# A change to a kernel

A Trainium2 kernel in raw Bass. Each change is traced through the code before it is run; then its result is given, and at the end why.

## The inputs

From the reference program:

~~~python
D_MODEL = 1024
BATCH = 1
SEQ = 256
DEPTH = 2
D_MIX = D_MODEL
GLA_WIDTH = D_MODEL // 4
N_GLA_HEADS = 4
GLA_DV = GLA_WIDTH // N_GLA_HEADS
GLA_DK = GLA_DV // 2
GLA_Q = N_GLA_HEADS * GLA_DK
GLA_V = N_GLA_HEADS * GLA_DV
GLA_RANK = 16
GATE_TEMP = 16.0
GLA_CHUNK = 64
DIFF_WIDTH = D_MODEL // 2
DIFF_DQK = 64
N_DIFF_HEADS = DIFF_WIDTH // (2 * DIFF_DQK)
DIFF_DV = 2 * DIFF_DQK
DIFF_QK = N_DIFF_HEADS * 2 * DIFF_DQK
DIFF_V = N_DIFF_HEADS * DIFF_DV
Q_BLOCK = 128
NUM_BUCKETS = 32
MAX_DISTANCE = 128
CONV_CH = D_MODEL // 4
CONV_K = 31
D_FF = 2816
PLE_DIM = 256
NORM_EPS = 1e-6
IN_SPLIT_SIZES = (GLA_Q, GLA_Q, GLA_V, GLA_V, GLA_RANK, GLA_RANK,
                  DIFF_QK, DIFF_QK, DIFF_V, CONV_CH, CONV_CH)
D_IN = GLA_Q * 2 + GLA_V * 2 + GLA_RANK * 2 + DIFF_QK * 2 + DIFF_V + CONV_CH * 2
kernel_name = "hybrid_gla_diffattn_conformer_encoder"
_drawn_inputs = setup_inputs
def setup_inputs(seed: int = 0) -> dict:
    key = jax.random.key(seed)
    ks = iter(jax.random.split(key, 40))
    def nrm(shape, scale):
        return jax.random.normal(next(ks), shape, jnp.float32) * scale
    def gain(shape):
        return 1.0 + 0.1 * jax.random.normal(next(ks), shape, jnp.float32)
    L = DEPTH
    return {
        "x": nrm((BATCH, SEQ, D_MODEL), 1.0),
        "p": nrm((DEPTH, BATCH, SEQ, PLE_DIM), 1.0),
        "ffn1_norm": gain((L, D_MODEL)),
        "ffn1_w_gate": nrm((L, D_MODEL, D_FF), D_MODEL ** -0.5),
        "ffn1_w_up": nrm((L, D_MODEL, D_FF), D_MODEL ** -0.5),
        "ffn1_w_down": nrm((L, D_FF, D_MODEL), D_FF ** -0.5),
        "mix_norm": gain((L, D_MODEL)),
        "w_in": nrm((L, D_MODEL, D_IN), D_MODEL ** -0.5),
        "w_out": nrm((L, D_MIX, D_MODEL), D_MIX ** -0.5),
        "gla_gk_up_f": nrm((L, GLA_RANK, GLA_Q), GLA_RANK ** -0.5),
        "gla_gk_bias_f": nrm((L, GLA_Q), 0.1),
        "gla_gk_up_b": nrm((L, GLA_RANK, GLA_Q), GLA_RANK ** -0.5),
        "gla_gk_bias_b": nrm((L, GLA_Q), 0.1),
        "gla_out_norm": gain((L, GLA_DV)),
        "diff_q_norm": gain((L, DIFF_DQK)),
        "diff_k_norm": gain((L, DIFF_DQK)),
        "diff_lambda": nrm((L, 4, DIFF_DQK), 0.1),
        "diff_out_norm": gain((L, DIFF_DV)),
        "rel_bias": nrm((NUM_BUCKETS, N_DIFF_HEADS, 2), 0.5),
        "conv_dw_w": nrm((L, CONV_K, CONV_CH), CONV_K ** -0.5),
        "conv_dw_b": nrm((L, CONV_CH), 0.02),
        "conv_norm_g": gain((L, CONV_CH)),
        "conv_norm_b": nrm((L, CONV_CH), 0.02),
        "ffn2_norm": gain((L, D_MODEL)),
        "ffn2_w_gate": nrm((L, D_MODEL, D_FF), D_MODEL ** -0.5),
        "ffn2_w_up": nrm((L, D_MODEL, D_FF), D_MODEL ** -0.5),
        "ffn2_w_down": nrm((L, D_FF, D_MODEL), D_FF ** -0.5),
        "ple_norm": gain((L, D_MODEL)),
        "ple_w_gate": nrm((L, D_MODEL, D_MODEL), D_MODEL ** -0.5),
        "ple_w_proj": nrm((L, PLE_DIM, D_MODEL), PLE_DIM ** -0.5),
    }
def setup_inputs(seed=0):
    import zlib
    import numpy as np
    out = dict(_drawn_inputs(seed))
    spreads = {}
    factors = {'gla_gk_bias_f': 6.095,
     'gla_gk_bias_b': 6.301,
     'conv_dw_b': 4.321,
     'conv_norm_b': 7.814,
     'ple_norm': 2.776}
    for name, (base, spread) in spreads.items():
        noise = np.random.default_rng([zlib.crc32(name.encode()), seed]).standard_normal(out[name].shape)
        drawn = base * np.exp(spread * noise) if base else spread * noise
        out[name] = __import__('jax').numpy.asarray(drawn.astype(out[name].dtype))
    for name, factor in factors.items():
        out[name] = (out[name] * factor).astype(out[name].dtype)
    return out
~~~

## The kernel

This version passes the check below. Parts that the changes do not touch are left out, as marked.

~~~python
from contextlib import ExitStack
import numpy as np
import concourse.bass as bass
from concourse import mybir
P = 128
DEPTH, SEQ, D = 2, 256, 1024
D_FF, D_IN, PLE_DIM = 2816, 2848, 256
TOKS = SEQ // P
KD = D // P
HEADS, DK, DV, CHUNK = 4, 32, 64, 64
DIFF_DQK, DIFF_DV = 64, 128
CONV_K, CONV_PAD = 31, 15
BUCKETS, MAX_DISTANCE = 32, 128
EPS = 1e-6
C_Q, C_K, C_V, C_O, C_LOW, C_DQ, C_DK, C_DV, C_CA, C_CG = 0, 128, 256, 512, 768, 800, 1312, 1824, 2336, 2592
GROUPS = [(C_CA, 512), (C_DQ, 512), (C_DK, 512), (C_DQ // 2, C_DQ // 2), (C_Q, C_DQ // 2), (C_DV, 512)]
S_CW, S_CB, S_CG, S_CBETA = 0, 62, 64, 66
S_GBF, S_GBB, S_GGLA, S_GQ, S_GK, S_GDIFF, S_ONE_LAM, S_LAM, S_LP, S_UP = 68, 69, 70, 71, 72, 73, 74, 75, 76, 332
S_N = 588
K_ID, K_ONE, K_EPS, K_ONE1, K_N = 0, 128, 256, 257, 258
M_BM, M_RST, M_TRI, M_N = 0, 256, 768, 1280
I_HOT, I_REL, I_N = 0, 512, 520
REL_N = 2 * SEQ - 1
WIN = P + SEQ
RING = 3
CHUNKS = D_FF // 256
DOWN = [3, 3, 3, 3, 3, 3, 4]
U_FFN = (0, 52)
U_IN, U_OUT, U_PP, U_PG = 36, 48, 88, 89
UNITS = 93
F_NORM = (0, 15, 22, 37, 41)
F_HT = (4, 26)
F_Y = 19
FILLS = 41
ACT_STEPS = 2
DVE_STEPS = 37
TAPS_AT = [5, 2, 4, 3, 1, 3, 2, 1, 1, 2]
TAPS_PE = (5, 2)
def trunk(nc, x, pt, gains, small, consts, masks, rel, w_gate, w_up, w_down, w_in, w_out, ple_gate, ple_proj, out,
          steps=None):
    f32, f32r, u32 = mybir.dt.float32, mybir.dt.float32r, mybir.dt.uint32
    ALU, ACT, AX = mybir.AluOpType, mybir.ActivationFunctionType, mybir.AxisListType
    act_steps, dve_steps = steps or (ACT_STEPS, DVE_STEPS)
    counted = {}
    scratch = nc.dram_tensor("rel_scratch", (8, P, 512), f32, kind="Internal")
    at = [16512]
    def place(name, shape, dt=f32, offset=None):
        n = 4 * int(np.prod(shape[1:]))
        n += -n % 32
        if offset is None:
            offset = at[0]
            at[0] += n
        return nc.alloc_sbuf_tensor_at(name, shape, dt, offset=offset)
    raw = [place(f"raw{i}", [P, 2048]) for i in range(RING)]
    whi = [place(f"whi{i}", [P, 2048], f32r) for i in range(RING)]
    wlo = [place(f"wlo{i}", [P, 2048], f32r) for i in range(RING)]
    X = place("X", [P, TOKS, D])
# ... lines 58 to 62 left out
    HT = [place(f"HT{s}", [P, D_FF // P, SEQ], f32r) for s in ("hi", "lo")]
    XS = place("XS", [P, TOKS, 512])
    ACC = XS
    SQ = place("SQ", [P, TOKS, 512])
    h_at = at[0]
    H = place("H", [P, 3, TOKS, 256])
    SG = place("SG", [P, TOKS, 256])
    GB = place("GB", [P, D])
    PT = place("PT", [P, 2, SEQ])
    PTS = [place(f"PT{s}", [P, 2, SEQ], f32r) for s in ("hi", "lo")]
    SM = place("SM", [P, S_N])
    CN = place("CN", [P, K_N])
    CM = place("CM", [P, M_N])
    wb_at = at[0]
    WB = place("WB", [P, 8, WIN])
    U = place("U", [P, 2, SEQ + 2 * CONV_PAD])
    STAT = place("STAT", [P, 128])
    assert at[0] <= 229344, at[0]
    PJ = place("PJ", [P, TOKS, D_IN], offset=ht_at)
    g_at = ht_at + 4 * TOKS * D_IN
    QK = place("QK", [P, 2, SEQ], offset=g_at)
    B = place("B", [P, 2, SEQ], offset=g_at + 2048)
    GA = place("GA", [P, 2, SEQ], offset=g_at + 2 * 2048)
    EP = place("EP", [P, 2, SEQ], offset=g_at + 3 * 2048)
    EN = place("EN", [P, 2, SEQ], offset=g_at + 4 * 2048)
    KET = place("KET", [P, 4, P], offset=g_at + 5 * 2048)
    LOW = place("LOW", [32, SEQ], offset=g_at + 6 * 2048)
    ST = place("ST", [P, 2, 3, 256], offset=g_at + 6 * 2048 + 1024)
    TG = place("TG", [P, 2, 256], offset=g_at + 6 * 2048 + 1024 + 6144)
    assert g_at + 6 * 2048 + 1024 + 6144 + 2048 <= ht_at + 2 * 4 * (D_FF // P) * SEQ
    VR = place("VR", [P, SEQ], offset=g_at + 4 * 2048)[:]
    AS = [place(f"AS{h}", [P, 512], offset=a0_at + 2048 * h) for h in range(4)]
    YC = place("YC", [P, 2, SEQ], offset=a0_at + 8192)
    DIAG = [place("DIAG0", [P, 2 * TAPS_PE[0], P], offset=g_at), place("DIAG1", [P, 2 * TAPS_PE[1], P], offset=a0_at + 10240)]
    assert TAPS_PE[0] <= 6 and TAPS_PE[1] <= 6 and sum(TAPS_AT) + sum(TAPS_PE) == CONV_K
    QT, KT = (place(n, [P, 4, SEQ], offset=a1_at + 8192 * i) for i, n in enumerate(("QT", "KT")))
    WT = [place(f"WT{i}", [P, 512], offset=a1_at + 8192 * i + 4096) for i in (0, 1)]
    SP = place("SP", [P, 2, 4, SEQ], offset=h_at)
    ON = place("ON", [BUCKETS, I_N], offset=wb_at)
    RT = place("RT", [8, 512], offset=wb_at + 4096)
    ident = CN[:, K_ID:K_ID + P]
    SS = STAT[:, 0:4]
    MS = STAT[:, 4:6]
    RS = STAT[:, 6:8]
    TT = STAT[:, 8:16]
    DC = STAT[:, 16:24]
    QS = STAT[:, 24:40]
    KS = STAT[:, 40:56]
    MX = STAT[:, 56:60]
    NX = STAT[:, 60:64]
    SUMS = STAT[:, 64:80]
    RC = STAT[:, 80:96]
    CF = STAT[:, 96:98]
    NLAM = STAT[:, 98:99]
    LE = STAT[:, 99:101]
    YS = STAT[:, 104:112]
    ZS = STAT[:, 112:120]
    LD = STAT[:, 120:122]
    bank = [nc.alloc_psum_tensor(f"bank{i}", [P, 512], f32) for i in range(8)]
    with ExitStack() as ctx:
        class Signal:
            def __init__(self, name, per_layer, primed=0):
                self.sem = ctx.enter_context(nc.semaphore(name))
                self.per_layer, self.primed = per_layer, primed
            def at(self, layer, n):
                return layer * self.per_layer + (self.primed + n)
        passed = {e: ctx.enter_context(nc.semaphore(f"passed_{e}")) for e in ("sp", "pool", "dve")}
        raw_ready = [Signal(f"raw_ready{i}", 32 * (UNITS // RING)) for i in range(RING)]
        hi_ready = Signal("hi_ready", UNITS)
        lo_ready = Signal("lo_ready", UNITS, RING)
        w_used = Signal("w_used", UNITS, RING)
        x_loaded = ctx.enter_context(nc.semaphore("x_loaded"))
        gain_rest_loaded = ctx.enter_context(nc.semaphore("gain_rest_loaded"))
        x_rest_loaded = ctx.enter_context(nc.semaphore("x_rest_loaded"))
        const_loaded = ctx.enter_context(nc.semaphore("const_loaded"))
        once_loaded = ctx.enter_context(nc.semaphore("once_loaded"))
        rel_stored = ctx.enter_context(nc.semaphore("rel_stored"))
        rel_loaded = ctx.enter_context(nc.semaphore("rel_loaded"))
        masks_loaded = ctx.enter_context(nc.semaphore("masks_loaded"))
        rel_psum = ctx.enter_context(nc.semaphore("rel_psum"))
        rt_copied = ctx.enter_context(nc.semaphore("rt_copied"))
        y_stored = ctx.enter_context(nc.semaphore("y_stored"))
        small_ready = Signal("small_ready", 16)
# ... lines 146 to 229 left out
        wg_v = w_gate.rearrange("j l (k p) n -> (j l) p k n", p=P)
        wu_v = w_up.rearrange("j l (k p) n -> (j l) p k n", p=P)
# ... lines 232 to 236 left out
        OUT_K = ((0, 1, 6, 7), (2, 3, 4, 5))
        unit_words = {}
        for f in (0, 1):
            for c in range(2 * CHUNKS):
                unit_words[U_FFN[f] + c] = 2048
            for d in range(14):
                unit_words[U_FFN[f] + 22 + d] = 512 * DOWN[d % 7]
        for g, (_, n) in enumerate(GROUPS):
            unit_words[U_IN + 2 * g] = unit_words[U_IN + 2 * g + 1] = 4 * n
        for u in (*range(U_OUT, U_OUT + 4), *range(U_PP, UNITS + 2)):
            unit_words[u] = 2048
        STATES = [((0, 0), (0, 2)), ((1, 2),), ((0, 1), (1, 1)), ((1, 3),)]
        PAIR = [(0, 1), (2, 3), (6, 7)]
        G_PAIR = [PAIR[1], PAIR[0]]
        def xhalf(half):
            return slice(512 * half, 512 * half + 512)
        def n_gu(f, c):
            return f * (CHUNKS + 2 + 8) + c
        N_DOWN = (CHUNKS, 2 * CHUNKS + 10)
        N_IN, N_OUT = CHUNKS + 2, CHUNKS + 8
        N_PG = 2 * CHUNKS + 12
        ENDS = {1: [(N_DOWN[0] + h, U_FFN[0] + 22 + 7 * h + 6) for h in (0, 1)],
# ... lines 259 to 261 left out
        ACC_PAIR = {1: (PAIR[2], PAIR[0]), 2: (PAIR[0], PAIR[1]), 3: (PAIR[2], PAIR[1]), 4: (PAIR[1], PAIR[1])}
        PP_PAIR = (PAIR[0], PAIR[2])
        def product_done(layer, n_first, last_unit, tok):
            if tok == 0:
                return gemm_tok0.sem, gemm_tok0.at(layer, n_first + 1)
            return w_used.sem, w_used.at(layer, last_unit + 1)
        block = ctx.enter_context(nc.Block())
        @block.sync
        def _(sp):
            sp.dma_start(CN[:], consts).then_inc(const_loaded, 16)
            sp.dma_start(X[:, :, xhalf(0)], x[:, :, xhalf(0)]).then_inc(x_loaded, 16)
            layer = 0
            def load(us, i, pieces):
                sp.wait_ge(lo_ready.sem, lo_ready.at(layer, 6 * i + (us + 1 - RING)))
                sp.sem_inc(passed["sp"], 1)
                for dst, src in pieces:
                    sp.dma_start(dst, src).then_inc(raw_ready[us % RING].sem, 16)
            def slot(us, k, n):
                return raw[us % RING][:, 0:k * n].rearrange("p (k n) -> p k n", k=k)
            def chunk(cs, i, u0, row):
                n0 = 768 * i + 256 * cs
                for kh in (0, 1):
                    s = slot(u0 + kh, 4, 512)
                    load(u0 + kh, i, [(s[:, :, 0:256], wg_v[row, :, 4 * kh:4 * kh + 4, bass.ds(n0, 256)]),
                                      (s[:, :, 256:512], wu_v[row, :, 4 * kh:4 * kh + 4, bass.ds(n0, 256)])])
            chunk(0, 0, 0, layer)
            sp.dma_start(X[:, :, xhalf(1)], x[:, :, xhalf(1)]).then_inc(x_rest_loaded, 16)
            with sp.Fori(0, DEPTH) as layer:
                def ffn(f):
                    row, u0 = DEPTH * f + layer, U_FFN[f]
                    if f:
                        chunk(0, 0, u0, row)
                    with sp.Fori(0, CHUNKS // 3) as i:
                        for cs in (1, 2, 3):
                            chunk(cs, i, u0 + 2 * cs, row)
                    chunk(CHUNKS - 1, 0, u0 + 2 * CHUNKS - 2, row)
                    for half in (0, 1):
                        k0 = 0
                        for d, n in enumerate(DOWN):
                            u = U_FFN[f] + 22 + 7 * half + d
                            s = slot(u, n, 512)
                            load(u, 0, [(s[:, 0:2], wd_v[f, layer, :, k0:k0 + 2, xhalf(half)]),
                                        (s[:, 2:n], wd_v[f, layer, :, k0 + 2:k0 + n, xhalf(half)])])
                            k0 += n
                ffn(0)
                for g, (c0, n) in enumerate(GROUPS):
                    for kh in (0, 1):
                        u = U_IN + 2 * g + kh
                        s = slot(u, 4, n)
                        load(u, 0, [(s[:, 2 * j:2 * j + 2], win_v[layer, :, 4 * kh + 2 * j:4 * kh + 2 * j + 2, c0:c0 + n])
                                    for j in (0, 1)])
                for kh in (0, 1):
                    for half in (0, 1):
                        u = U_OUT + 2 * kh + half
                        s = slot(u, 4, 512)
                        load(u, 0, [(s[:, 2 * j:2 * j + 2],
                                     wout_v[layer, :, OUT_K[kh][2 * j]:OUT_K[kh][2 * j] + 2, xhalf(half)])
                                    for j in (0, 1)])
                ffn(1)
                s = slot(U_PP, 2, 1024)
                load(U_PP, 0, [(s[:, j:j + 1], pp_v[layer, :, j:j + 1, :]) for j in (0, 1)])
                for half in (0, 1):
                    for kh in (0, 1):
                        u = U_PG + 2 * half + kh
                        s = slot(u, 4, 512)
                        load(u, 0, [(s[:, 2 * j:2 * j + 2], pg_v[layer, :, 4 * kh + 2 * j:4 * kh + 2 * j + 2, xhalf(half)])
                                    for j in (0, 1)])
                chunk(0, 0, UNITS, layer + 1)
            for half in (0, 1):
                for tok in (0, 1):
                    sp.wait_ge(x_half.sem, x_half.at(DEPTH - 1, 12 + 2 * half + tok + 1))
                    sp.dma_start(out[:, tok, xhalf(half)], X[:, tok, xhalf(half)]).then_inc(y_stored, 16)
            sp.wait_ge(y_stored, 64)
        @block.gpsimd
        def _(pool):
            pool.dma_start(ON[:], rel).then_inc(once_loaded, 16)
            pool.dma_start(GB[:, xhalf(0)], gains[0:1, xhalf(0)].partition_broadcast(P)).then_inc(gain_ready.sem, 16)
            pool.wait_ge(raw_ready[0].sem, 32)
            pool.dma_start(GB[:, xhalf(1)], gains[0:1, xhalf(1)].partition_broadcast(P)).then_inc(gain_rest_loaded, 16)
            pool.wait_ge(rt_copied, 1)
            pool.wait_ge(hi_ready.sem, 20)
            pool.dma_start(scratch.ap(), RT[:].unsqueeze(1).to_broadcast([8, P, 512])).then_inc(rel_stored, 16)
            pool.wait_ge(rel_stored, 16)
            pool.dma_start(WB[:], bass.AP(scratch, P - 1, [[511, P], [512 * P, 8], [1, WIN]])).then_inc(rel_loaded, 16)
            pool.dma_start(CM[:], masks).then_inc(masks_loaded, 16)
            with pool.Fori(0, DEPTH) as layer:
                pool.wait_ge(x_half.sem, x_half.at(layer, 0))
                pool.dma_start(SM[:], small[layer]).then_inc(small_ready.sem, 16)
                pool.dma_start(PT[:], pt[layer]).then_inc(pt_ready.sem, 16)
                for q in (1, 2, 3, 4):
                    pool.wait_ge(xs_ready.sem, xs_ready.at(layer, 4 * q))
                    pool.dma_start(GB[:], gains[bass.ds(4 * layer + q, 1), :].partition_broadcast(P)).then_inc(gain_ready.sem, 16)
                    if q == 1:
                        pool.wait_ge(w_used.sem, w_used.at(layer, U_OUT))
                        pool.sem_inc(passed["pool"], 1)
                        for h in range(4):
                            nc.gpsimd.memset(AS[h][:], 0.0).then_inc(as_zero.sem, 1)
        @block.scalar
        def _(act):
            one, eps = CN[:, K_ONE1:K_ONE1 + 1], CN[:, K_EPS:K_EPS + 1]
            act.wait_ge(const_loaded, 16)
            act.wait_ge(rel_psum, 1)
            nc.scalar.activation(RT[:], bank[0][0:8, :], ACT.Copy).then_inc(rt_copied, 1)
            layer = 0
            chain = [0]
            def link(ins):
                chain[0] += 1
                ins.then_inc(act_step.sem, 1)
                act.wait_ge(act_step.sem, act_step.at(layer, chain[0]))
            def split(u, i=0):
                act.wait_ge(w_used.sem, w_used.at(layer, 6 * i + (u + 1 - RING)))
                act.wait_ge(raw_ready[u % RING].sem, raw_ready[u % RING].at(layer, 64 * i + 32 * (u // RING + 1)))
                n = unit_words[u]
                nc.scalar.activation(whi[u % RING][:, 0:n], raw[u % RING][:, 0:n], ACT.Copy).then_inc(hi_ready.sem, 1)
            def fill_hi(dst, n, b, gain=1.0):
                act.wait_ge(tp_full.sem, tp_full.at(layer, n + 1))
                src = bank[b][:]
                if len(dst.shape) == 3:
                    src = src.rearrange("p (k t) -> p k t", k=dst.shape[1])
                nc.scalar.activation(dst, src, ACT.Copy, scale=gain).then_inc(tp_hi.sem, 1)
            def norm_fill(q, j, A):
                half, tok = j // 2, j % 2
                fill_hi(A[0][:, 4 * half:4 * half + 4, P * tok:P * tok + P], F_NORM[q] + j, 4 + tok)
            def square(q, half, tok):
                act.wait_ge(x_half.sem, x_half.at(layer, 4 * q - 4 + (2 * half + tok + 1) if q else 0))
                if q:
                    act.wait_ge(rstd_ready.sem, rstd_ready.at(layer, q))
                if 4 * q + 2 * half + tok >= 2:
                    act.wait_ge(sq_done.sem, sq_done.at(layer, 4 * q + 2 * half + tok - 1))
                nc.scalar.activation(SQ[:, tok, :], X[:, tok, xhalf(half)], ACT.Square,
                                     accum_out=SS[:, 2 * tok + half:2 * tok + half + 1]).then_inc(sq_done.sem, 1)
            for tok in (0, 1):
                norm_fill(0, tok, A0)
            split(0)
            split(1)
            with act.Fori(0, DEPTH) as layer:
                def head(q, A, u):
                    norm_fill(q, 2, A)
                    norm_fill(q, 3, A)
                    split(u)
                    if q == 0:
                        act.wait_ge(x_rest_loaded, 16)
                    square(q, 1, 0)
                    square(q, 1, 1)
                def head_sqrt(q):
                    act.wait_ge(ms_ready.sem, ms_ready.at(layer, q + 1))
                    nc.scalar.activation(MS, MS, ACT.Sqrt).then_inc(sd_ready.sem, 1)
                def silu(f, c, i=0):
                    for tok in (0, 1):
                        act.wait_ge(*product_done(layer, 3 * i + n_gu(f, c), 6 * i + U_FFN[f] + 2 * c + 1, tok))
                        act.wait_ge(h_ready.sem, h_ready.at(layer, 6 * i + (2 * (f * CHUNKS + c - 1) + tok + 1)))
                        nc.scalar.activation(SG[:, tok, :], bank[PAIR[c % 3][tok]][:, 0:256], ACT.Silu,
                                             scale=RS[:, tok:tok + 1]).then_inc(silu_ready.sem, 1)
                def ht_fill(f, c, i=0):
                    fill_hi(HT[0][:, bass.ds(6 * i + 2 * c, 2), :], 3 * i + (F_HT[f] + c), 4)
                def ffn(f, next_A):
                    q, u0 = 2 * f, U_FFN[f]
                    def chunk(cs, i):
                        split(u0 + 2 * cs + 2, i)
                        silu(f, cs - 1, i)
                        split(u0 + 2 * cs + 3, i)
                        ht_fill(f, cs - 1, i)
                    head(q, A0, u0 + 2)
                    head_sqrt(q)
                    split(u0 + 3)
                    act.wait_ge(rstd_ready.sem, rstd_ready.at(layer, q + 1))
                    with act.Fori(0, CHUNKS // 3) as i:
                        for cs in (1, 2, 3):
                            chunk(cs, i)
                    chunk(CHUNKS - 1, 0)
                    for d in range(14):
                        split(u0 + 22 + d + 2)
                        if d == 0:
                            silu(f, CHUNKS - 1)
                        if d == 1:
                            ht_fill(f, CHUNKS - 1)
                        if d == 8:
                            square(q + 1, 0, 0)
                            square(q + 1, 0, 1)
                        if d == 9:
                            norm_fill(q + 1, 0, next_A)
                            norm_fill(q + 1, 1, next_A)
# ... lines 444 to 446 left out
                def evacuate(g):
                    c0, n = GROUPS[g]
                    for tok in (0, 1):
                        act.wait_ge(*product_done(layer, N_IN + g, U_IN + 2 * g + 1, tok))
                        if g == 0 and tok == 0:
                            act.wait_ge(rstd_ready.sem, rstd_ready.at(layer, 2))
                        nc.scalar.activation(PJ[:, tok, c0:c0 + n], bank[G_PAIR[g % 2][tok]][:, 0:n], ACT.Copy,
                                             scale=RS[:, tok:tok + 1]).then_inc(proj_ready.sem, 1)
                def square_qk(i, c0):
                    for tok in (0, 1):
                        act.wait_ge(proj_ready.sem, proj_ready.at(layer, 2 * (1 + i) + tok + 1))
                        if i:
                            act.wait_ge(dqk_ms.sem, dqk_ms.at(layer, 1))
                        ins = nc.scalar.activation(SQ[:, tok, :], PJ[:, tok, c0:c0 + 512], ACT.Square)
                    ins.then_inc(dqk_sq.sem, 1)
                def sqrt_qk(i):
                    act.wait_ge(dqk_ms.sem, dqk_ms.at(layer, i + 1))
                    S_ = (QS, KS)[i]
                    nc.scalar.activation(S_, S_, ACT.Sqrt).then_inc(dqk_sd.sem, 1)
                def transposed_qk(i, b):
                    act.wait_ge(dqk_T.sem, dqk_T.at(layer, i + 1))
                    dst = (QT, QT, KT, KT)[i][:, 2 * (i % 2):2 * (i % 2) + 2, :]
                    nc.scalar.activation(dst, bank[b][:].rearrange("p (h t) -> p h t", h=2), ACT.Copy,
                                         scale=SM[:, S_GQ + i // 2:S_GQ + i // 2 + 1]).then_inc(dqk_ready.sem, 1)
                def softmax(h):
                    act.wait_ge(sc_biased.sem, sc_biased.at(layer, h + 1))
                    for j in range(4):
                        ins = nc.scalar.activation(SP[:, h % 2, j, :], SP[:, h % 2, j, :], ACT.Exp, bias=NX[:, j:j + 1],
                                                   accum_out=SUMS[:, 4 * h + j:4 * h + j + 1])
                    ins.then_inc(p_ready.sem, 1)
                def wT_copy(h):
                    act.wait_ge(wT_psum.sem, wT_psum.at(layer, h + 1))
                    if h >= 2:
                        act.wait_ge(o_psum.sem, o_psum.at(layer, h - 1))
                    nc.scalar.activation(WT[h % 2][:], bank[5][:], ACT.Copy).then_inc(wT_ready.sem, 1)
                def diagonals(i):
                    for j in range(TAPS_PE[i]):
                        for ct in (0, 1):
                            col = S_CW + CONV_K * ct + (sum(TAPS_AT) + i * TAPS_PE[0] + j)
                            ins = nc.scalar.activation(DIAG[i][:, 2 * j + ct, :], ident, ACT.Copy, scale=SM[:, col:col + 1])
                    ins.then_inc(diag_ready.sem, 1)
# ... lines 488 to 498 left out
                nc.scalar.activation(U[:, :, CONV_PAD:CONV_PAD + SEQ], bank[6][:].rearrange("p (c t) -> p c t", c=2),
                                     ACT.Copy, scale=0.5).then_inc(conv_in.sem, 1)
                split(42)
                evacuate(1)
# ... lines 503 to 521 left out
                act.wait_ge(low_T.sem, low_T.at(layer, 1))
                nc.scalar.activation(LOW[:], bank[4][0:32, 0:SEQ], ACT.Copy).then_inc(low_ready.sem, 1)
                split(47)
                evacuate(4)
# ... lines 526 to 535 left out
                act.wait_ge(qk_T.sem, qk_T.at(layer, 1))
                nc.scalar.activation(QK[:].rearrange("p a b -> p (a b)"), bank[4][:], ACT.Copy).then_inc(qk_ready.sem, 1)
                act.wait_ge(lam_d.sem, lam_d.at(layer, 1))
                nc.scalar.activation(LE, LD, ACT.Exp).then_inc(lam_e.sem, 1)
# ... lines 540 to 549 left out
                act.wait_ge(ket_T.sem, ket_T.at(layer, 1))
                nc.scalar.activation(KET[:].rearrange("p a b -> p (a b)"), bank[4][:], ACT.Copy).then_inc(ket_ready.sem, 1)
                diagonals(0)
                softmax(2)
# ... lines 554 to 585 left out
                act.wait_ge(conv_act.sem, conv_act.at(layer, 1))
                nc.scalar.activation(A1[0][:, 6:8, :].rearrange("p a b -> p (a b)"), yc, ACT.Copy).then_inc(conv_hi.sem, 1)
                act.wait_ge(o_ms.sem, o_ms.at(layer, 1))
                nc.scalar.activation(ZS, ZS, ACT.Sqrt).then_inc(o_sd.sem, 1)
# ... lines 590 to 599 left out
                act.wait_ge(pt_ready.sem, pt_ready.at(layer, 16))
                act.wait_ge(w_used.sem, w_used.at(layer, U_FFN[1] + 22 + 12))
                nc.scalar.activation(PTS[0][:], PT[:], ACT.Copy).then_inc(pt_hi.sem, 1)
                head(3, A1, 90)
                split(91)
# ... lines 605 to 621 left out
        def _(dve):
# ... lines 623 to 626 left out
            nc.vector.memset(STAT[:, 124:125], 0.0).then_inc(tp_lo.sem, 1)
            nc.vector.memset(STAT[:, 125:126], 0.0).then_inc(lo_ready.sem, RING)
            nc.vector.memset(STAT[:, 126:127], 0.0).then_inc(h_ready.sem, 6)
            layer = 0
            chain = [0]
            def link(ins):
                chain[0] += 1
                ins.then_inc(dve_step.sem, 1)
                dve.wait_ge(dve_step.sem, dve_step.at(layer, chain[0]))
            def split(u, i=0):
                dve.wait_ge(hi_ready.sem, hi_ready.at(layer, 6 * i + (u + 1)))
                n = unit_words[u]
                nc.vector.tensor_tensor(wlo[u % RING][:, 0:n], raw[u % RING][:, 0:n],
                                        whi[u % RING][:, 0:n].bitcast(f32), ALU.subtract).then_inc(lo_ready.sem, 1)
            def fill_lo(hi, lo, n, b, gain=None):
                dve.wait_ge(tp_hi.sem, tp_hi.at(layer, n + 1))
                src = bank[b][:]
                if len(lo.shape) == 3:
                    src = src.rearrange("p (k t) -> p k t", k=lo.shape[1])
                if gain is None:
                    ins = nc.vector.tensor_tensor(lo, src, hi.bitcast(f32), ALU.subtract)
                else:
                    ins = nc.vector.scalar_tensor_tensor(lo, src, gain, hi.bitcast(f32), ALU.mult, ALU.subtract)
                ins.then_inc(tp_lo.sem, 1)
            def norm_fill(q, j, A):
                half, tok = j // 2, j % 2
                v = [a[:, 4 * half:4 * half + 4, P * tok:P * tok + P] for a in A]
                fill_lo(v[0], v[1], F_NORM[q] + j, 4 + tok)
            def update(q, half, tok):
                first, last_unit = ENDS[q][half]
                dve.wait_ge(*product_done(layer, first, last_unit, tok))
                xv = X[:, tok, xhalf(half)]
                nc.vector.scalar_tensor_tensor(xv, bank[ACC_PAIR[q][half][tok]][:], 1.0 if q == 2 else 0.5, xv,
                                               ALU.mult, ALU.add).then_inc(x_half.sem, 1)
            def scaled(q, half, tok):
                if half == 0 and tok == 0:
                    dve.wait_ge(gain_ready.sem, gain_ready.at(layer, 16 * q))
                dve.wait_ge(x_half.sem, x_half.at(layer, 4 * q - 4 + 2 * half + tok + 1 if q else 0))
                if half:
                    dve.wait_ge(tp_full.sem, tp_full.at(layer, F_NORM[q] + tok + 1))
                nc.vector.tensor_tensor(XS[:, tok, :], X[:, tok, xhalf(half)], GB[:, xhalf(half)],
                                        ALU.mult).then_inc(xs_ready.sem, 1)
            scaled(0, 0, 0)
            scaled(0, 0, 1)
            norm_fill(0, 0, A0)
            norm_fill(0, 1, A0)
            split(0)
            split(1)
            with dve.Fori(0, DEPTH) as layer:
                def head(q, A, u):
                    if q == 0:
                        dve.wait_ge(x_rest_loaded, 16)
                        dve.wait_ge(gain_rest_loaded, 16)
                    for tok in (0, 1):
                        if q:
                            update(q, 1, tok)
                        scaled(q, 1, tok)
                    if q == 2:
                        split(53)
                    for tok in (0, 1):
                        norm_fill(q, 2 + tok, A)
                    split(u)
                    dve.wait_ge(sq_done.sem, sq_done.at(layer, 4 * q + 4))
                    ss = SS.rearrange("p (t h) -> p t h", t=2)
                    link(nc.vector.tensor_tensor(MS, ss[:, :, 0], ss[:, :, 1], ALU.add))
                    nc.vector.tensor_scalar(MS, MS, 1 / D, EPS, ALU.mult, ALU.add).then_inc(ms_ready.sem, 1)
                def head_rstd(q):
                    dve.wait_ge(sd_ready.sem, sd_ready.at(layer, q + 1))
                    if q < 3:
                        nc.vector.reciprocal(RS, MS).then_inc(rstd_ready.sem, 1)
                    else:
                        link(nc.vector.reciprocal(RS, MS))
                        nc.vector.tensor_scalar(RS, RS, 0.5, None, ALU.mult).then_inc(rstd_ready.sem, 1)
                def hidden(f, c, i=0):
                    for tok in (0, 1):
                        dve.wait_ge(silu_ready.sem, silu_ready.at(layer, 6 * i + (2 * (f * CHUNKS + c) + tok + 1)))
                        nc.vector.scalar_tensor_tensor(H[:, c % 3, tok, :], bank[PAIR[c % 3][tok]][:, 256:512],
                                                       RS[:, tok:tok + 1], SG[:, tok, :],
                                                       ALU.mult, ALU.mult).then_inc(h_ready.sem, 1)
                def ht_fill(f, c, i=0):
                    v = [a[:, bass.ds(6 * i + 2 * c, 2), :] for a in HT]
                    fill_lo(v[0], v[1], 3 * i + (F_HT[f] + c), 4)
                def ffn(f, next_A):
                    q, u0 = 2 * f, U_FFN[f]
                    def chunk(cs, i):
                        split(u0 + 2 * cs + 2, i)
                        hidden(f, cs - 1, i)
                        split(u0 + 2 * cs + 3, i)
                        ht_fill(f, cs - 1, i)
                    head(q, A0, u0 + 2)
                    head_rstd(q)
                    split(u0 + 3)
                    with dve.Fori(0, CHUNKS // 3) as i:
                        for cs in (1, 2, 3):
                            chunk(cs, i)
                    chunk(CHUNKS - 1, 0)
                    for d in range(14):
                        split(u0 + 22 + d + 2)
                        if d == 0:
                            hidden(f, CHUNKS - 1)
                        if d == 1:
                            ht_fill(f, CHUNKS - 1)
                        if d == 7:
                            update(q + 1, 0, 0)
                            update(q + 1, 0, 1)
                            scaled(q + 1, 0, 0)
                            scaled(q + 1, 0, 1)
                        if d == 9:
                            norm_fill(q + 1, 0, next_A)
                            norm_fill(q + 1, 1, next_A)
# ... lines 737 to 751 left out
                def ms_qk(i):
                    dve.wait_ge(dqk_sq.sem, dqk_sq.at(layer, i + 1))
                    S_ = (QS, KS)[i]
                    link(nc.vector.tensor_reduce(S_, SQ[:].rearrange("p t (g d) -> p (t g) d", d=DIFF_DQK), AX.X, ALU.add))
                    nc.vector.tensor_scalar(S_, S_, 1 / DIFF_DQK, EPS, ALU.mult, ALU.add).then_inc(dqk_ms.sem, 1)
                def norm_qk(i, c0):
                    dve.wait_ge(dqk_sd.sem, dqk_sd.at(layer, i + 1))
                    S_ = (QS, KS)[i]
                    link(nc.vector.reciprocal(S_, S_))
                    for tok in (0, 1):
                        v = PJ[:, tok, c0:c0 + 512].rearrange("p (g d) -> p g d", d=DIFF_DQK)
                        r = S_[:, 8 * tok:8 * tok + 8].unsqueeze(2).to_broadcast([P, 8, DIFF_DQK])
                        ins = nc.vector.tensor_tensor(v, v, r, ALU.mult)
                    ins.then_inc(dqk_n.sem, 1)
# ... lines 766 to 779 left out
                def masked(h):
                    dve.wait_ge(gla_sc.sem, gla_sc.at(layer, h + 1))
                    dve.wait_ge(as_zero.sem, as_zero.at(layer, h + 1))
                    dve.sem_inc(passed["dve"], 1)
                    nc.vector.copy_predicated(AS[h][:], CM[:, M_TRI:M_TRI + 512].bitcast(u32),
                                              bank[(2, 3, 0, 1)[h]][:]).then_inc(gla_a.sem, 1)
# ... lines 786 to 801 left out
                def combine(h):
                    dve.wait_ge(p_ready.sem, p_ready.at(layer, h + 1))
                    r = RC[:, 4 * h:4 * h + 4]
                    link(nc.vector.reciprocal(r, SUMS[:, 4 * h:4 * h + 4]))
                    link(nc.vector.scalar_tensor_tensor(CF, SUMS[:, 4 * h:4 * h + 2], NLAM, r[:, 2:4], ALU.mult, ALU.mult))
                    for t in (0, 1):
                        ins = nc.vector.scalar_tensor_tensor(SP[:, h % 2, t, :], SP[:, h % 2, 2 + t, :], CF[:, t:t + 1],
                                                             SP[:, h % 2, t, :], ALU.mult, ALU.add)
                    ins.then_inc(w_ready.sem, 1)
                bm = CM[:, M_BM:M_BM + 256]
                bm2 = bm.unsqueeze(1).to_broadcast([P, 2, 256])
                def b2(b):
                    return bank[b][:].rearrange("p (a e) -> p a e", a=2)
# ... lines 815 to 861 left out
                link(nc.vector.tensor_tensor(b3[:, 4:8], g3[:, 4:8], b3[:, 4:8], ALU.subtract))
                nc.vector.tensor_tensor(g3, tb, b3, ALU.subtract).then_inc(b_ready.sem, 1)
                dve.wait_ge(lam_e.sem, lam_e.at(layer, 1))
                link(nc.vector.tensor_tensor(NLAM, LE[:, 1:2], LE[:, 0:1], ALU.subtract))
# ... lines 866 to 910 left out
                nc.vector.tensor_tensor(a2, a2, bank[4][:, 0:SEQ].unsqueeze(1).to_broadcast([P, 2, SEQ]),
                                        ALU.subtract).then_inc(ln_centred.sem, 1)
                split(49)
                dve.wait_ge(gla_sq.sem, gla_sq.at(layer, 2))
# ... lines 915 to 950 left out
                lo6 = A1[1][:, 6:8, :].rearrange("p a b -> p (a b)")
                nc.vector.tensor_tensor(lo6, yc, hi6.bitcast(f32), ALU.subtract).then_inc(conv_lo.sem, 1)
                dve.wait_ge(o_sd.sem, o_sd.at(layer, 1))
                link(nc.vector.reciprocal(ZS, ZS))
# ... lines 955 to 972 left out
                dve.wait_ge(pt_hi.sem, pt_hi.at(layer, 1))
                nc.vector.tensor_tensor(PTS[1][:], PT[:], PTS[0][:].bitcast(f32), ALU.subtract).then_inc(pt_lo.sem, 1)
                head(3, A1, 90)
                split(91)
                head_rstd(3)
                for half in (0, 1):
                    for tok in (0, 1):
                        dve.wait_ge(pg_tanh.sem, pg_tanh.at(layer, 2 * half + tok + 1))
                        if half == 0 and tok == 0:
                            dve.wait_ge(w_used.sem, w_used.at(layer, U_PP + 1))
                        nc.vector.scalar_tensor_tensor(SQ[:, tok, :], SQ[:, tok, :], 1.0, bank[PP_PAIR[half][tok]][:],
                                                       ALU.add, ALU.mult).then_inc(pg_mul.sem, 1)
# ... lines 985 to 997 left out
        def _(pe):
# ... lines 999 to 1001 left out
            pe.wait_ge(const_loaded, 16)
            nc.tensor.matmul(bank[4][:, 0:P], ident, ident, start=True, stop=True).then_inc(w_used.sem, RING)
            layer = 0
            def product(out, a, k, tok, slot, j, n, n_cols, first, last, col=0):
                t = slice(P * tok, P * tok + P)
                c = slice(n * j + col, n * j + col + n_cols)
                nc.tensor.matmul(out, a[0][:, k, t], whi[slot][:, c], start=first, stop=False)
                nc.tensor.matmul(out, a[0][:, k, t], wlo[slot][:, c], start=False, stop=False)
                return nc.tensor.matmul(out, a[1][:, k, t], whi[slot][:, c], start=False, stop=last)
            def unit_tok0(u, a, ks, pair, first, last, n=512, i=0):
                pe.wait_ge(lo_ready.sem, lo_ready.at(layer, 6 * i + (u + 1)))
                for j, k in enumerate(ks):
                    ins = product(bank[pair[0]][:, 0:n], a, k, 0, u % RING, j, n, n,
                                  first and j == 0, last and j == len(ks) - 1)
                if last:
                    ins.then_inc(gemm_tok0.sem, 1)
            def unit_tok1(u, a, ks, pair, first, last, n=512):
                for j, k in enumerate(ks):
                    ins = product(bank[pair[1]][:, 0:n], a, k, 1, u % RING, j, n, n,
                                  first and j == 0, last and j == len(ks) - 1)
                ins.then_inc(w_used.sem, 1)
            def unit(*args):
                unit_tok0(*args)
                unit_tok1(*args)
            def fill(n, b, blocks, waited):
                pe.wait_ge(tp_lo.sem, tp_lo.at(layer, n - waited))
                for j, src in enumerate(blocks):
                    ins = nc.tensor.transpose(bank[b][:, P * j:P * j + P], src, ident)
                ins.then_inc(tp_full.sem, 1)
            def norm_fill(q, j):
                tok = j % 2
                pe.wait_ge(xs_ready.sem, xs_ready.at(layer, 4 * q + j + 1))
                fill(F_NORM[q] + j, 4 + tok, [XS[:, tok, P * k:P * k + P] for k in range(4)], 1 if j else 0)
            norm_fill(0, 0)
            norm_fill(0, 1)
            with pe.Fori(0, DEPTH) as layer:
                def ht_fill(f, c, i=0):
                    pe.wait_ge(h_ready.sem, h_ready.at(layer, 6 * i + (2 * (f * CHUNKS + c) + 2)))
                    fill(3 * i + (F_HT[f] + c), 4, [H[:, c % 3, tok, P * ft:P * ft + P] for ft in (0, 1) for tok in (0, 1)], 0)
                def half_head(q):
                    norm_fill(q, 2)
                    norm_fill(q, 3)
                def ffn(f):
                    q, u0 = 2 * f, U_FFN[f]
                    def chunk(cs, i):
                        pe.wait_ge(h_ready.sem, h_ready.at(layer, 6 * i + (2 * (f * CHUNKS + cs - 3) + 2)))
                        pair, u = PAIR[cs % 3], u0 + 2 * cs
                        unit_tok0(u, A0, range(4), pair, True, False, 512, i)
                        unit_tok1(u, A0, range(4), pair, True, False)
                        unit_tok0(u + 1, A0, range(4, 8), pair, False, True, 512, i)
                        ht_fill(f, cs - 1, i)
                        unit_tok1(u + 1, A0, range(4, 8), pair, False, True)
                    pe.wait_ge(tp_lo.sem, tp_lo.at(layer, F_NORM[q] + 2))
                    unit_tok0(u0, A0, range(4), PAIR[0], True, False)
                    half_head(q)
                    unit_tok1(u0, A0, range(4), PAIR[0], True, False)
                    pe.wait_ge(tp_lo.sem, tp_lo.at(layer, F_NORM[q] + 4))
                    unit(u0 + 1, A0, range(4, 8), PAIR[0], False, True)
                    with pe.Fori(0, CHUNKS // 3) as i:
                        for cs in (1, 2, 3):
                            chunk(cs, i)
                    chunk(CHUNKS - 1, 0)
                    for half in (0, 1):
                        k0 = 0
                        pair = ACC_PAIR[q + 1][half]
                        for d, n in enumerate(DOWN):
                            u = u0 + 22 + 7 * half + d
                            if half == 0:
                                pe.wait_ge(tp_lo.sem, tp_lo.at(layer, F_HT[f] + (k0 + n - 1) // 2 + 1))
                            if d == 0:
                                pe.wait_ge(h_ready.sem, h_ready.at(layer, 2 * (f * CHUNKS + (8, 9 + f)[half]) + 2))
                            unit_tok0(u, HT, range(k0, k0 + n), pair, d == 0, d == 6)
                            if half == 0 and d == 1:
                                ht_fill(f, CHUNKS - 1)
                            unit_tok1(u, HT, range(k0, k0 + n), pair, d == 0, d == 6)
                            k0 += n
                            if half == 1 and d == 1:
                                norm_fill(q + 1, 0)
                            if half == 1 and d == 2:
                                norm_fill(q + 1, 1)
# ... lines 1082 to 1099 left out
                def transposes(b, blocks, signal, rows=P):
                    for j, src in enumerate(blocks):
                        ins = nc.tensor.transpose(bank[b][0:rows, P * j:P * j + P], src, ident)
                    ins.then_inc(signal.sem, 1)
                def proj_unit(u):
                    g, kh = (u - U_IN) // 2, (u - U_IN) % 2
                    pe.wait_ge(proj_ready.sem, proj_ready.at(layer, 2 * (g - 2) + 2))
                    n, pair = GROUPS[g][1], G_PAIR[g % 2]
                    unit(u, A0, range(4 * kh, 4 * kh + 4), pair, kh == 0, kh == 1, n)
                def diff_scores(h):
                    if h:
                        pe.wait_ge(sc_biased.sem, sc_biased.at(layer, h))
                    for t in (0, 1):
                        for m in (0, 1):
                            r = slice(64 * m, 64 * m + 64)
                            ins = nc.tensor.matmul(bank[6 + m][:, SEQ * t:SEQ * t + SEQ], QT[r, h, P * t:P * t + P],
                                                   KT[r, h, :], start=True, stop=True)
                    ins.then_inc(sc_psum.sem, 1)
                def gla_scores(h):
                    r = slice(DK * h, DK * h + DK)
                    for d in (0, 1):
                        for tok in (0, 1):
                            o = P * (2 * d + tok)
                            t = slice(P * tok, P * tok + P)
                            ins = nc.tensor.matmul(bank[(2, 3, 0, 1)[h]][:, o:o + P], EN[r, d, t], EP[r, d, t],
                                                   start=True, stop=True)
                    ins.then_inc(gla_sc.sem, 1)
                def transpose_w(h):
                    pe.wait_ge(w_ready.sem, w_ready.at(layer, h + 1))
                    if h == 0:
                        pe.wait_ge(z_min.sem, z_min.at(layer, 1))
                    else:
                        pe.wait_ge(wT_ready.sem, wT_ready.at(layer, h))
                    transposes(5, [SP[:, h % 2, t, P * kt:P * kt + P] for kt in (0, 1) for t in (0, 1)], wT_psum)
                def values(h):
                    pe.wait_ge(wT_ready.sem, wT_ready.at(layer, h + 1))
                    for t in (0, 1):
                        for kt in (0, 1):
                            ins = nc.tensor.matmul(bank[6 + t][:, DIFF_DV * h:DIFF_DV * h + DIFF_DV],
                                                   WT[h % 2][:, P * (2 * kt + t):P * (2 * kt + t) + P],
                                                   PJ[:, kt, C_DV + DIFF_DV * h:C_DV + DIFF_DV * h + DIFF_DV],
                                                   start=kt == 0, stop=kt == 1)
                    ins.then_inc(o_psum.sem, 1)
                def conv_taps(i):
                    pe.wait_ge(diag_ready.sem, diag_ready.at(layer, i + 1))
                    for j in range(TAPS_PE[i]):
                        tap = sum(TAPS_AT) + i * TAPS_PE[0] + j
                        for ct in (0, 1):
                            ins = nc.tensor.matmul(bank[4][:, SEQ * ct:SEQ * ct + SEQ], DIAG[i][:, 2 * j + ct, :],
                                                   U[:, ct, tap:tap + SEQ], start=i == 0 and j == 0 and ct == 0,
                                                   stop=i == 1 and j == TAPS_PE[1] - 1, skip_group_check=True)
                    if i == 1:
                        ins.then_inc(conv_pe.sem, 1)
# ... lines 1153 to 1245 left out
                def gla_part(half):
                    pe.wait_ge(lo_ready.sem, lo_ready.at(layer, U_OUT + half + 1))
                    for tok in (0, 1):
                        for j in (0, 1):
                            product(bank[OUT_PAIR[half][tok]][:], A1, j, tok, (U_OUT + half) % RING, j, 512, 512,
                                    j == 0, False)
                def conv_part(half):
                    for tok in (0, 1):
                        for j in (2, 3):
                            ins = product(bank[OUT_PAIR[half][tok]][:], A1, 4 + j, tok, (U_OUT + half) % RING, j, 512, 512,
                                          False, False)
                    ins.then_inc(w_used.sem, 1)
                OUT_PAIR = ACC_PAIR[2]
                values(3)
# ... lines 1260 to 1275 left out
                ffn(1)
                pe.wait_ge(lo_ready.sem, lo_ready.at(layer, U_PP + 1))
                pe.wait_ge(pt_lo.sem, pt_lo.at(layer, 1))
                pe.wait_ge(x_half.sem, x_half.at(layer, 10))
                for half in (0, 1):
                    for tok in (0, 1):
                        for k in (0, 1):
                            ins = product(bank[PP_PAIR[half][tok]][:], PTS, k, tok, U_PP % RING, k, 1024, 512,
                                          k == 0, k == 1, 512 * half)
                            if half == 1 and tok == 1 and k == 1:
                                ins.then_inc(w_used.sem, 1)
                half_head(3)
                pe.wait_ge(tp_lo.sem, tp_lo.at(layer, F_NORM[3] + 2))
# ... lines 1289 to 1299 left out
def bucket_one_hot():
    rel = np.arange(REL_N) - (SEQ - 1)
    nb = BUCKETS // 2
    exact = nb // 2
    n = np.abs(rel)
    large = exact + (np.log(np.maximum(n, 1).astype(np.float32) / np.float32(exact))
                     / np.float32(np.log(MAX_DISTANCE / exact)) * np.float32(nb - exact)).astype(np.int32)
    bucket = (rel > 0) * nb + np.where(n < exact, n, np.minimum(large, nb - 1))
    return (bucket[None, :] == np.arange(BUCKETS)[:, None]).astype(np.float32)
def kernel(x, p, ffn1_norm, ffn1_w_gate, ffn1_w_up, ffn1_w_down, mix_norm, w_in, w_out,
# ... lines 1310 to 1317 left out
    A = np.asarray
# ... lines 1319 to 1323 left out
    for col, v in ((S_GGLA, gla_out_norm), (S_GQ, diff_q_norm), (S_GK, diff_k_norm), (S_GDIFF, diff_out_norm)):
        small[:, :, col] = np.tile(A(v), (1, P // A(v).shape[1]))
# ... lines 1326 to 1357 left out
    def build(steps):
        nc = bacc.Bacc("TRN2", target_bir_lowering=False, num_devices=1)
        args = [nc.dram_tensor(n, v.shape, mybir.dt.from_np(v.dtype), kind="ExternalInput").ap() for n, v in inputs.items()]
        args.append(nc.dram_tensor("out", (P, TOKS, D), mybir.dt.float32, kind="ExternalOutput").ap())
        return nc, trunk(nc, *args, steps=steps)
# ... lines 1363 to 1369 left out
~~~

## The check

Each version is built for the chip and then run in the instruction-level simulator with its race detector on. The run must end, and the outputs must be finite and agree with the reference within bounds. A version can fail by a data race, a semaphore race, a deadlock, NaN or inf, wrong values, a read of memory that it has not written, or a refusal by the build. The simulator fills memory that was never written with NaN and refuses most reads of bytes that still belong to an earlier tile.

## Change 1, to the kernel above

~~~diff
--- before.py
+++ after.py
@@ -127,7 +127,9 @@
             def at(self, layer, n):
                 return layer * self.per_layer + (self.primed + n)
         passed = {e: ctx.enter_context(nc.semaphore(f"passed_{e}")) for e in ("sp", "pool", "dve")}
-        raw_ready = [Signal(f"raw_ready{i}", 32 * (UNITS // RING)) for i in range(RING)]
+        raw_ready = [Signal(f"raw_ready{i}", 32 * (UNITS // RING), 0 if i else -16) for i in range(RING)]
+        first_gates = ctx.enter_context(nc.semaphore("first_gates"))
+        first_hi = ctx.enter_context(nc.semaphore("first_hi"))
         hi_ready = Signal("hi_ready", UNITS)
         lo_ready = Signal("lo_ready", UNITS, RING)
         w_used = Signal("w_used", UNITS, RING)
@@ -284,7 +286,11 @@
                     s = slot(u0 + kh, 4, 512)
                     load(u0 + kh, i, [(s[:, :, 0:256], wg_v[row, :, 4 * kh:4 * kh + 4, bass.ds(n0, 256)]),
                                       (s[:, :, 256:512], wu_v[row, :, 4 * kh:4 * kh + 4, bass.ds(n0, 256)])])
-            chunk(0, 0, 0, layer)
+            s = slot(0, 4, 512)
+            sp.dma_start(s[:, :, 0:256], wg_v[0, :, 0:4, 0:256]).then_inc(first_gates, 16)
+            sp.dma_start(s[:, :, 256:512], wu_v[0, :, 0:4, 0:256]).then_inc(raw_ready[0].sem, 16)
+            s = slot(1, 4, 512)
+            load(1, 0, [(s[:, :, 0:256], wg_v[0, :, 4:8, 0:256]), (s[:, :, 256:512], wu_v[0, :, 4:8, 0:256])])
             sp.dma_start(X[:, :, xhalf(1)], x[:, :, xhalf(1)]).then_inc(x_rest_loaded, 16)
             with sp.Fori(0, DEPTH) as layer:
                 def ffn(f):
@@ -392,7 +398,11 @@
                                      accum_out=SS[:, 2 * tok + half:2 * tok + half + 1]).then_inc(sq_done.sem, 1)
             for tok in (0, 1):
                 norm_fill(0, tok, A0)
-            split(0)
+            act.wait_ge(w_used.sem, w_used.at(layer, 1 - RING))
+            for j, (ready, n, done) in enumerate(((first_gates, 16, first_hi), (raw_ready[0].sem, 16, hi_ready.sem))):
+                act.wait_ge(ready, n)
+                v = [b[0][:].rearrange("p (k n) -> p k n", k=4)[:, :, 256 * j:256 * j + 256] for b in (whi, raw)]
+                nc.scalar.activation(v[0], v[1], ACT.Copy).then_inc(done, 1)
             split(1)
             with act.Fori(0, DEPTH) as layer:
                 def head(q, A, u):
@@ -670,7 +680,11 @@
             scaled(0, 0, 1)
             norm_fill(0, 0, A0)
             norm_fill(0, 1, A0)
-            split(0)
+            for j, ready in enumerate((first_hi, hi_ready.sem)):
+                dve.wait_ge(ready, 1)
+                v = [b[0][:].rearrange("p (k n) -> p k n", k=4)[:, :, 256 * j:256 * j + 256] for b in (wlo, raw, whi)]
+                ins = nc.vector.tensor_tensor(v[0], v[1], v[2].bitcast(f32), ALU.subtract)
+            ins.then_inc(lo_ready.sem, 1)
             split(1)
             with dve.Fori(0, DEPTH) as layer:
                 def head(q, A, u):
~~~

### Trace

**Step 1. The diff, hunk by hunk.**
- Hunk 1: `raw_ready[0]` gets `primed=-16`. Two semaphores are added, `first_gates` and `first_hi`.
- Hunk 2 (SP): `chunk(0, 0, 0, layer)` is unrolled. Unit 0's gate DMA increments `first_gates` and its up DMA increments `raw_ready[0]`. Unit 1 still uses `load`. One `wait_ge(lo_ready...)` and one `sem_inc(passed["sp"], 1)` disappear.
- Hunk 3 (ACT): `split(0)` becomes two copies of columns 0:256 and 256:512 of each k block of `raw[0]` into `whi[0]`. They signal `first_hi` and then `hi_ready`.
- Hunk 4 (DVE): `split(0)` becomes two subtracts into `wlo[0]`. Only the second increments `lo_ready`.

**Step 2. Who else uses `raw_ready`?** The users printed are SP's `load`, ACT's `split`, ACT's new block, and one on GpSimd: `pool.wait_ge(raw_ready[0].sem, 32)`. That last is a literal, not a call of `at()`, so the priming does not move it. Step 6 returns to it.

**Step 3. Does the ACT count still match over the loops?** `at(layer, n)` for ring slot 0 is 992 * layer - 16 + n, because 32 * (93 // 3) = 992.
- Unit 0: real value 16. The new block waits for the literal 16.
- Unit 3, layer 0, i = 0: n = 32 * 2 = 64, so the threshold is 48. Real value is 16 + 32 = 48.
- Unit 9 (i = 1, u = 3): n = 64 + 64 = 128, threshold 112. Slot 0 has then taken units 0, 3, 6 and 9: 16 + 96 = 112.
- Unit 93, the next layer's unit 0, loaded by `chunk(0, 0, UNITS, layer + 1)`: n = 32 * 32 = 1024, threshold 1008. Real value is 16 + 31 * 32 = 1008.
- Layer 1, unit 3: 992 - 16 + 64 = 1040, and 1008 + 32 = 1040.

Slots 1 and 2 keep `primed` 0 and their two increments per unit. ACT's thresholds are all whole batches.

**Step 4. Are the removed SP wait and increment needed?** The removed wait was `lo_ready.at(0, 0 + 1 - 3)` = 3 - 2 = 1. DVE's priming memset with `.then_inc(lo_ready.sem, RING)` satisfied it. It guarded `raw[0]` before anything had touched it, so the first DMA overwrites no reader's data. Unit 1 still waits for 3 - 1 = 2 and unit 2 for 3, also met by the priming. Unit 3 waits for 4, which only unit 0's lo split supplies. No printed line waits on `passed["sp"]`, so one increment fewer starves none of them.

**Step 5. Are the halves complete and ordered for the readers?** `raw[0]` is [P, 2048], viewed as k = 4 by n = 512. j = 0 covers 0:256, exactly the gate DMA's destination; j = 1 covers 256:512, the up DMA's. Together the two copies fill `whi[0]` and the two subtracts fill `wlo[0]`. ACT waits `first_gates` >= 16 before half 0 and `raw_ready[0]` >= 16 before half 1. Each is the only 16 posted so far, because unit 3 is held behind `lo_ready` 4.

DVE waits `first_hi` >= 1 and then `hi_ready` >= 1. Each can first be met only by its own copy. `whi` is f32r and is bitcast to f32 for reading, as in `split`. All three operands are SBUF starting at partition 0, and the 3-D views are ordinary free-dimension steps.

Only DVE's second subtract signals. The Trainium skill describes VectorE's queue as strict FIFO, with the next operation held behind the previous one's pipeline drain. The two subtracts write disjoint columns and neither reads the other's result. PE's unit 0 products wait for `lo_ready` 4, which follows both waits on ACT's copies and both subtracts. SP's overwrite of `raw[0]` by unit 3 waits for the same 4. The data path closes there.

**Step 6. What does GpSimd's `wait_ge(raw_ready[0].sem, 32)` now mean?** Before the change, unit 0's two DMAs took the semaphore 0 -> 32. The threshold 32 was the sum of both, so it had one meaning: unit 0 landed.

Now unit 0 leaves the semaphore at 16. The next increments come from `chunk(1, 0, ...)`, unit 3, whose `load` issues two DMAs back to back:
`sp.dma_start(dst, src).then_inc(raw_ready[us % RING].sem, 16)`
They take the value from 16 to 48. The threshold 32 lies halfway.

Either the gate DMA or the up DMA can bring the sixteen that meets it. So can a mixture, such as eight engine completions from each. The Trainium skill's DMA page states that completion is not FIFO per issuing engine, and warns that two DMAs in flight sharing one semaphore can satisfy an intermediate threshold before either has fully landed. SP places no wait between the two pieces. The wait can therefore be met by different increments.

**Step 7. Does that wait also deadlock?** Unit 3 needs `lo_ready` 4, which needs unit 0's splits. ACT reaches them after `norm_fill(0, 0)` and `norm_fill(0, 1)`, which use only half 0 of `X` and `GB`. The first `GB` DMA precedes the Pool wait, so no cycle arises there. `GB[:, xhalf(1)]` is issued after unit 3 starts landing. DVE's `head(0)` waits for `gain_rest_loaded` after its two unit splits, so unit 3 is not behind it. SP's second half of `X` is issued before the loop. `pool.wait_ge(hi_ready.sem, 20)` comes after the `GB` DMA is issued. The start is later, but it advances.

**Step 8. Does the ambiguous wait corrupt data?** What follows it writes `GB` columns 512:1024, which no unit 3 DMA touches, and their reader waits on `gain_rest_loaded`. Values do not depend on which increment meets the wait. The fault is in the semaphore itself, which the check also judges.

**Step 9. Weighing.** The halves, the ring counts and the lo/hi ordering hold. The literal 32 on GpSimd was not adjusted with the priming. It now falls between two concurrent unit 3 DMAs, on every schedule in which both are in flight. No deadlock or wrong value precedes it. The forecast is a semaphore race at `pool.wait_ge(raw_ready[0].sem, 32)`. The remaining doubt is whether the detector reports a wait whose ambiguity harms no data.

Verdict before the run: it fails with a semaphore race (chance of passing: 14 in 100).

### Result

The version failed with a semaphore race.

~~~text
SemaphoreRace: Pool (I-1059) waits for semaphore $103 raw_ready0 >= 32, which can be met by SP (I-110) (incremented it to 16), SP (I-158) (incremented it to 32) and also by SP (I-110) (incremented it to 16), SP (I-159) (incremented it to 48): on hardware the wait may pass after either.
~~~

## Trying a fix

Step 6 found this fault: Pool's literal 32 (I-1059) lies between unit 0's 16 from SP I-110 and the unpaced unit 3 pair, I-158 and I-159, which ends at 48. The literal must follow the priming of -16 and count only I-110.

~~~diff
--- before.py
+++ after.py
@@ -343,5 +343,6 @@
             pool.dma_start(ON[:], rel).then_inc(once_loaded, 16)
             pool.dma_start(GB[:, xhalf(0)], gains[0:1, xhalf(0)].partition_broadcast(P)).then_inc(gain_ready.sem, 16)
-            pool.wait_ge(raw_ready[0].sem, 32)
+            pool.wait_ge(first_gates, 16)
+            pool.wait_ge(raw_ready[0].sem, 16)
             pool.dma_start(GB[:, xhalf(1)], gains[0:1, xhalf(1)].partition_broadcast(P)).then_inc(gain_rest_loaded, 16)
             pool.wait_ge(rt_copied, 1)
~~~

Pool now waits for both unit 0 DMAs, each counted by one batch of 16. Unit 3's increments follow SP's wait for lo_ready 4, which follows ACT's wait on that same 16, so they are ordered after the counted one. Nothing else increments first_gates. Neither wait needs Pool's own work, so no cycle arises. The risk left is a fault elsewhere that the first message hid, such as a left-out user of raw_ready. Chance of passing: 91 in 100.

The patched version passed the check.

The run confirms that waiting for 16 on `first_gates` and 16 on `raw_ready[0]` cures the fault for the check; it was not run on a chip. It keeps the halved first unit and gives up nothing: as before the change, Pool waits for both halves of unit 0. No run tested the `first_gates` line alone. The code shows another place: waiting on Pool for `hi_ready` 1, which ACT raises after both halves.

## Why change 1 failed

The check's rule is that an increment which a wait did not count, but which can help to meet it in place of a counted one, must be ordered after the wait or after the increments that it counted; whichever of I-158 and I-159 meets the wait, the other is ordered after neither. The Trainium skill's DMA page supports it: completion is not FIFO per issuing engine. In the passing kernel, unit 0's two DMAs reached exactly the literal, and unit 3 stayed behind `lo_ready` 4, so both were required. The DMA that the wait guards fills `GB[:, xhalf(1)]`, which no weight load touches.

On a chip. Only the checker objects to this; by the code and the pages no harm to the result on a chip follows (not run).

The trace in hindsight. Step 6 decided it, and the recounted thresholds 48, 112, 1008 and 1040 in step 3 hold. Step 3 labels unit 9 "(i = 1, u = 3)", which is how SP's `load` reaches it; ACT reaches it as `split(u0 + 2 * cs + 3, i)` with `cs` 3 and `i` 0, so n = 32 * 4 = 128 and the threshold is the same 112.

Step 5 overstates the page with "the next operation held behind the previous one's pipeline drain". The Vector page adds that a next op that is not held starts earlier, and these two subtracts share start quadrants. It decided nothing, as their columns are disjoint.

Step 2's list omits SP's new direct `sp.dma_start(...)` on `raw_ready[0]`, which step 6 counts anyway.

The first result settles step 9's doubt: the check reports the ambiguity even where no data depends on it. The patched version shows that no second fault was hidden behind it.

To carry over. When a change moves some increments off a semaphore or shifts its base through a helper, look for waits that use a literal instead of the helper, and recount whether each threshold still falls on a batch boundary or now lies between two DMAs in flight together.
